# Two modulated layers with feed-forward blocks, gated convolution mixer and windowed attention

A Trainium2 kernel in Tile, and a series of changes to it. Each change is traced through the code, then its result is given.

The kernel keeps five 128-token tiles of the residual in `X` and a working copy in `Y`, and runs feed-forward, convolution and attention stages over them. Each fp32 operand of an `mm3` product is split into a high and a low float32r tile, and `mm3` adds three matmuls into one PSUM bank; weights arrive through `wload` and rotate through the slots of tags `wh` and `wl`. Attention walks 80 steps of token tile, head pair and half, tracing scores two steps ahead of the transposes and values one step behind, while `prepare` fills the next tile's `qs` and `kw`. Tile draws the semaphores from the reads and writes it sees, and `InOrder` keeps the tensor, vector and scalar engines in the order in which the code issues their work.

## The inputs

The reference program's inputs, by name, type and shape:

~~~text
x_prompt: float32 [1, 128, 1024]
x_sample: float32 [1, 512, 1024]
cache_k: float32 [1, 1, 128, 4, 64]
cache_v: float32 [1, 1, 128, 4, 64]
c: float32 [1, 1024]
c_ctx: float32 [1024]
w_mod: float32 [2, 1024, 9216]
b_mod: float32 [2, 9216]
norm_w: float32 [2, 6, 1024]
ffn_w_gate: float32 [2, 2, 1024, 2816]
ffn_w_up: float32 [2, 2, 1024, 2816]
ffn_w_down: float32 [2, 2, 2816, 1024]
cm_w_in: float32 [1, 1024, 2048]
cm_conv_w: float32 [1, 31, 512]
cm_conv_b: float32 [1, 512]
cm_conv_ln_g: float32 [1, 512]
cm_conv_ln_b: float32 [1, 512]
cm_sgu_ln_g: float32 [1, 512]
cm_sgu_ln_b: float32 [1, 512]
cm_sgu_w: float32 [1, 4, 128, 128]
cm_sgu_b: float32 [1, 4, 128]
cm_w_out: float32 [1, 1024, 1024]
attn_w_qkv: float32 [1, 1024, 1536]
attn_w_o: float32 [1, 1024, 1024]
attn_sink: float32 [1, 16]
~~~

## The kernel

This version passes the check below. Parts that the changes do not touch are left out, as marked.

~~~python
import numpy as np
import concourse.bass as bass
import concourse.tile as tile
from concourse import mybir
F32 = mybir.dt.float32
F32R = mybir.dt.float32r
BF16 = mybir.dt.bfloat16
I32 = mybir.dt.int32
AF = mybir.ActivationFunctionType
ALU = mybir.AluOpType
AX = mybir.AxisListType
P = 128
D = 1024
KC = 8
NT = 5
T = NT * P
NP = 128
NS = 512
FF = 2816
NJ = 22
CW = 31
HALF = CW // 2
SP = NP + HALF + NS
EPS = 1e-6
NEG = -1e30
PARTS = [(0, 5), (5, 10), (10, 16), (16, 22)]
GA, GB = (0, 384), (384, 640)
GROUPS = [GA, GB]
def weave(main, fill, every=3):
    fill = list(fill)
    for n, f in enumerate(main):
        f()
        if n % every == every - 1 and fill:
            fill.pop(0)()
    for f in fill:
        f()
def segs(lo, hi):
    out = []
    if lo < NP:
        out.append((lo, min(hi, NP), 0))
    if hi > NP:
        out.append((max(lo, NP), hi, 1))
    return out
MARK = lambda name: None
class InOrder:
    def __init__(self, tc, engine):
        self.tc, self.engine, self.last = tc, engine, None
    def __getattr__(self, name):
        method = getattr(self.engine, name)
        def call(*args, **kw):
            i = method(*args, **kw)
            if self.last is not None:
                self.tc.add_manual_dep(i.ins, self.last.ins.name, mybir.DependencyInfo(
                    mybir.DependencyClass.NoSync, mybir.DependencyReason.DATA), reason="order")
            self.last = i
            return i
        return call
class Core:
    def __init__(self, tc):
        nc = tc.nc
        self.tensor, self.vector, self.scalar = (InOrder(tc, e) for e in (nc.tensor, nc.vector, nc.scalar))
        self.gpsimd, self.sync = nc.gpsimd, nc.sync
class Builder:
    def __init__(self, tc, a, ctx):
        self.tc, self.nc, self.a = tc, Core(tc), a
        self.n = 0
        pool = lambda name, bufs, **kw: ctx.enter_context(tc.tile_pool(name=name, bufs=bufs, **kw))
# ... lines 68 to 76 left out
    def nm(self, s):
        self.n += 1
        return f"{s}_{self.n}"
    def const(self, shape, name, dt=F32):
        return self.cp.tile(shape, dt, tag=name, name=name)
    def act(self, dt=F32, w=T, lo=False):
        return self.actp.tile([P, w], dt, tag="actl" if lo else "acth", name=self.nm("act"))
    def pair(self, w=T):
        return self.act(F32R, w), self.act(F32R, w, lo=True)
    def w(self, width, dt=F32R, lo=False):
        return self.wp.tile([P, width], dt, tag="wl" if lo else "wh", name=self.nm("w"))
    def wpair(self, width):
        return self.w(width), self.w(width, lo=True)
    def raw(self, width):
        return self.rawp.tile([P, width], F32, tag="raw", name=self.nm("raw"))
    def tmp(self, width, dt=F32):
        return self.tmpp.tile([P, width], dt, tag="tmp", name=self.nm("tmp"))
    def sm(self, width, tag="sm", dt=F32):
        return self.smallp.tile([P, width], dt, tag=tag, name=self.nm(tag))
    def ps(self):
        return self.psp.tile([P, 512], F32, tag="ps", name=self.nm("ps"))
    def split(self, src, hi, lo):
        self.nc.scalar.activation(out=hi, in_=src, func=AF.Copy)
        self.nc.vector.tensor_tensor(out=lo, in0=src, in1=hi.bitcast(F32), op=ALU.subtract)
    def wload(self, dram, nblk, blk=P):
        n = nblk * blk
        raw = self.raw(n)
        dst = raw if len(dram.shape) == 2 else raw.rearrange("p (a b) -> p a b", a=dram.shape[1])
        self.nc.sync.dma_start(out=dst, in_=dram)
        hi, lo = self.wpair(n)
        self.split(raw, hi, lo)
        return [(hi[:, b * blk:(b + 1) * blk], lo[:, b * blk:(b + 1) * blk]) for b in range(nblk)]
    def fetch(self, key, dram, nblk, blk=P):
        if key not in self.fetched:
            self.fetched[key] = self.wload(dram, nblk, blk)
    def take(self, key, dram, nblk, blk=P):
        self.fetch(key, dram, nblk, blk)
        return self.fetched.pop(key)
    def mm3(self, out, w, x, first, last):
        mm = self.nc.tensor.matmul
        mm(out, w[0], x[0], start=first, stop=False)
        mm(out, w[0], x[1], start=False, stop=False)
        mm(out, w[1], x[0], start=False, stop=last)
    def proj(self, w, h, g):
        n = g[1] - g[0]
        ps = self.ps()
        for k in range(len(h)):
            self.mm3(ps[:, :n], w[k], tuple(t[:, g[0]:g[1]] for t in h[k]), k == 0, k == len(h) - 1)
        return ps[:, :n]
    def proj2(self, ws, h, g, inserts=None):
        n = g[1] - g[0]
        pss = [self.ps() for _ in ws]
        for k in range(KC):
            if inserts and k in inserts:
                inserts[k]()
            for ps, w in zip(pss, ws):
                self.mm3(ps[:, :n], w[k], tuple(t[:, g[0]:g[1]] for t in h[k]), k == 0, k == KC - 1)
        return [ps[:, :n] for ps in pss]
    def proj_tok(self, ps, h, w, t):
        n = len(h)
        for k in range(n):
            x = tuple(u[:, t * P:(t + 1) * P] for u in h[k])
            self.mm3(ps, x, w[k], k == 0, k == n - 1)
    def rsqrt_ops(self, ssq, scale):
        V = self.nc.vector
# ... lines 142 to 152 left out
    def rsqrt(self, ssq, scale):
        y, ops = self.rsqrt_ops(ssq, scale)
        for f in ops:
            f()
        return y
    def background(self, n):
        for _ in range(n):
            if self.bg:
                self.bg.pop(0)()
    def hi_lo(self, src, mods, c, lo, h):
        nc = self.nc
        G, shift = mods
        n = src.shape[-1]
        t = self.tmp(n)
        for s, e, cond in segs(lo, lo + n):
            nc.scalar.activation(out=t[:, s - lo:e - lo], in_=src[:, s - lo:e - lo], func=AF.Identity,
                                 scale=G[:, cond, c:c + 1], bias=shift[:, cond, c:c + 1])
        hi = h[c][0][:, lo:lo + n]
        nc.scalar.activation(out=hi, in_=t, func=AF.Copy)
        return lambda: nc.vector.tensor_tensor(out=h[c][1][:, lo:lo + n], in0=t, in1=hi.bitcast(F32), op=ALU.subtract)
    def turn(self, tiles, c):
        ps = self.ps()
        for i, t in enumerate(tiles):
            self.nc.tensor.transpose(ps[:, i * P:(i + 1) * P], self.y[t][:, c * P:(c + 1) * P], self.ident)
        return ps[:, :len(tiles) * P]
    def tail(self, last, nxt, fetches):
# ... lines 179 to 185 left out
        def sq(t, second):
            n = t + 1 if second else t
            if n not in ssq:
                ssq[n] = self.sm(2, "ssq")
            src = self.x[t] if second else self.y[t]
            junk = self.y[t] if second else self.tmp(D, BF16)
            c = 0 if second else 1
            nc.scalar.activation(out=junk, in_=src, func=AF.Square, accum_out=ssq[n][:, c:c + 1])
        def newton(n):
            lo, hi = (1, 2) if n == 0 or out else (0, 2) if n < NT else (0, 1)
            y, ops = self.rsqrt_ops(ssq.pop(n)[:, lo:hi], 1.0 / D)
            if lo == 0:
                rs["x", n - 1] = y[:, 0:1]
            if hi == 2:
                rs["y", n] = y[:, hi - lo - 1:hi - lo]
            return ops
        def resid(t):
            y, x = self.y[t], self.x[t]
            V.scalar_tensor_tensor(out=y, in0=y, scalar=rs["y", t], in1=self.ggrow[:, 1 if t else 0, :],
                                   op0=ALU.mult, op1=ALU.mult)
            V.tensor_tensor(out=x, in0=x, in1=y, op=ALU.add)
        def scale(t):
            V.tensor_scalar_mul(self.y[t], self.x[t], rs["x", t])
# ... lines 209 to 221 left out
        def products(t, inserts=()):
            ops, add = last(t)
            for n, f in enumerate(ops):
                if n < len(inserts):
                    inserts[n]()
                f()
            return add
# ... lines 229 to 232 left out
        resid(0)
        sq(0, True)
        add()
        sq(1, False)
# ... lines 237 to 239 left out
        resid(1)
        sq(1, True)
        add()
        sq(2, False)
        lows = []
        def first(c):
            lows.append(self.hi_lo(self.turn([0], c), nxt, c, 0, h))
        ops, add = last(3)
        for n, f in enumerate(ops):
            if n < 4:
                first(2 * n)
                first(2 * n + 1)
            f()
            if n == 1:
                weave(newton(2), lows)
                lows.clear()
        scale(1)
        resid(2)
        sq(2, True)
        for f in lows:
            f()
        add()
        sq(3, False)
        ops, add = last(4)
        for f in ops[:-1]:
            f()
        for f in fetches[:2]:
            f()
        weave(newton(3), [])
# ... lines 269 to 271 left out
        resid(3)
        for c in range(KC):
            if c == KC - 2:
                ops[-1]()
                add()
            low = self.hi_lo(self.turn([1, 2], c), nxt, c, P, h)
            if c == 2:
                sq(3, True)
            low()
        sq(4, False)
# ... lines 282 to 289 left out
        def rest():
            for c in range(KC):
                self.hi_lo(self.turn([3, 4], c), nxt, c, 3 * P, h)()
        return h, rest
    def mod_chunk(self, l, ch):
        nc = self.nc
        raw = self.raw(D)
        nc.sync.dma_start(out=raw, in_=self.a["wmodT"][l, ch])
        for cond in range(2):
            scr = self.tmpp.tile([P, D], BF16, tag="modscr", name=self.nm("scr"), bufs=1)
            nc.vector.tensor_tensor_reduce(out=scr, in0=raw, in1=self.cbc[:, cond, :], scale=1.0, scalar=0.0,
                                           op0=ALU.mult, op1=ALU.add,
                                           accum_out=self.mraw[l][:, cond, ch:ch + 1])
    def mod_final(self, l, slot, what):
        V = self.nc.vector
# ... lines 305 to 318 left out
    def gate_rows(self, l, slot, n):
        nc = self.nc
        cond, half = n // 2, n % 2
        dgs = []
        for i in range(4):
            dg = self.sm(P, "dg")
            nc.gpsimd.tensor_scalar_mul(dg, self.ident, self.gg[l][slot][:, cond, 4 * half + i:4 * half + i + 1])
            dgs.append(dg)
        def products():
            ps = self.ps()
            for i, dg in enumerate(dgs):
                nc.tensor.matmul(ps[:, i * P:(i + 1) * P], self.ones, dg, start=True, stop=True)
            nc.scalar.activation(out=self.ggrow[:, cond, half * 512:half * 512 + 512], in_=ps, func=AF.Copy)
        return products
    def queue_mods(self, l, slot, what):
        r = range(0, 16) if what == 0 else range(16, 24)
        for k in r:
            self.bg.append(lambda ch=24 * slot + k: self.mod_chunk(l, ch))
        last = self.bg.pop()
        self.bg.append(lambda: (last(), self.mod_final(l, slot, what)))
    def drain(self):
        while self.bg:
            self.bg.pop(0)()
    def ffn_weight(self, l, i, j, w):
        return (w, l, i, j), self.a[w][l, i, j], KC
    def glu(self, pg, pu, out, g):
        nc = self.nc
        t = self.tmp(g[1] - g[0])
        nc.scalar.activation(out=t, in_=pg, func=AF.Silu)
        nc.vector.tensor_tensor(out=t, in0=t, in1=pu, op=ALU.mult)
        self.split(t, out[0][:, g[0]:g[1]], out[1][:, g[0]:g[1]])
    def ffn(self, l, i, h, lead, nxt, fetches, started=None):
# ... lines 351 to 353 left out
        def weights(j):
            if j not in ws:
                ws[j] = [self.take(*self.ffn_weight(l, i, j, w)) for w in ("wg", "wu")]
            return ws[j]
        def unit(j, g, inserts=None):
            w = weights(j)
            if j not in gs:
                gs[j] = self.pair()
            self.glu(*self.proj2(w, h, g, inserts), gs[j], g)
# ... lines 363 to 373 left out
        for pi, (j0, j1) in enumerate(PARTS):
            wd = []
            final = pi == len(PARTS) - 1
            def wdown(half):
                return [p for j in range(j0, j1, 2) for m in [min(2, j1 - j)]
                        for p in self.wload(a["wd"][l, i, j:j + m, :, half * 512:half * 512 + 512]
                                            .rearrange("j p m -> p j m"), m, 512)]
# ... lines 381 to 397 left out
            gp = [gs.pop(j) for j in range(j0, j1)]
            def evac(ps, t, half):
                ys = self.y[t][:, half * 512:half * 512 + 512]
                if pi == 0:
                    nc.scalar.activation(out=ys, in_=ps, func=AF.Copy)
                else:
                    nc.vector.tensor_tensor(out=ys, in0=ys, in1=ps, op=ALU.add)
# ... lines 405 to 416 left out
            else:
                wd += [self.wload(a["wd"][l, i, jj], 2, 512) for jj in range(j0 + 4, j1)]
                return self.tail(self.last_products(gp, wd), nxt, fetches)
    def last_products(self, xs, ws, xsel=lambda x, t: tuple(u[:, t * P:(t + 1) * P] for u in x)):
        def last(t):
            pss = [self.ps(), self.ps()]
            def step(k):
                for half in range(2):
                    self.mm3(pss[half], xsel(xs[k], t), ws[k][half], k == 0, k == len(xs) - 1)
            def add():
                for half in range(2):
                    ys = self.y[t][:, half * 512:half * 512 + 512]
                    self.nc.vector.tensor_tensor(out=ys, in0=ys, in1=pss[half], op=ALU.add)
            return [lambda k=k: step(k) for k in range(len(xs))], add
        return last
    def conv_weight(self, c):
        return ("win", c), self.a["win"][c], KC
    def conv_gmlp(self, h, lead, nxt, fetches):
        nc, a = self.nc, self.a
        V = nc.vector
        cwt = self.cw
        conv, gcs, wcs, sh, taps = {}, {}, {}, {}, []
        def tap(n):
            for _ in range(n):
                if taps:
                    taps.pop(0)()
        def weights(c):
            if c not in wcs:
                wcs[c] = self.take(*self.conv_weight(c)), self.take(*self.conv_weight(4 + c))
            return wcs[c]
        def conv_unit(c, g, inserts=None):
            w = weights(c)
            if c not in gcs:
                gcs[c] = self.act(w=SP) if c < 2 else self.Y[:, 2560 + SP * (c - 2):2560 + SP * (c - 1)]
                nc.gpsimd.memset(gcs[c][:, NP:NP + HALF], 0.0)
            gc = gcs[c]
            pv, pg = self.proj2(w, h, g, inserts)
            t = self.tmp(g[1] - g[0])
            nc.scalar.activation(out=t, in_=pg, func=AF.Sigmoid)
            for s, e, cond in segs(*g):
                off = HALF * cond
                V.tensor_tensor(out=gc[:, off + s:off + e], in0=t[:, s - g[0]:e - g[0]],
                                in1=pv[:, s - g[0]:e - g[0]], op=ALU.mult)
        def queue_taps(c):
            gc = gcs[c]
            acc = conv[c] = self.act(w=SP)
            taps.append(lambda: V.tensor_scalar(out=acc, in0=gc, scalar1=cwt[:, c, HALF:HALF + 1],
                                                scalar2=self.cb[:, c:c + 1], op0=ALU.mult, op1=ALU.add))
            for k in range(CW):
                if k != HALF:
                    d = k - HALF
                    o0, o1 = max(0, -d), SP - max(0, d)
                    taps.append(lambda k=k, d=d, o0=o0, o1=o1: V.scalar_tensor_tensor(
                        out=acc[:, o0:o1], in0=gc[:, o0 + d:o1 + d], scalar=cwt[:, c, k:k + 1],
                        in1=acc[:, o0:o1], op0=ALU.mult, op1=ALU.add))
        NE = CW + 1
        def shifted(c):
            gc = gcs[c]
            pr = self.act(w=4 * (NP + NE - 4), lo=True).rearrange("p (q w) -> p q w", q=4)
            sa = [self.act(w=NS + NE - 4, lo=True) for _ in range(4)]
            nc.gpsimd.memset(pr, 0.0)
            for q in range(4):
                nc.gpsimd.memset(sa[q], 0.0)
                for s in range(4):
                    src = gc[32 * q:32 * q + 32, :]
                    j0 = HALF - s
                    rows = slice(32 * s, 32 * s + 32)
                    w = pr.shape[-1]
                    nc.sync.dma_start(out=pr[rows, q, j0:min(j0 + NP, w)], in_=src[:, 0:min(NP, w - j0)])
                    w = sa[q].shape[-1]
                    nc.sync.dma_start(out=sa[q][rows, j0:min(j0 + NS, w)],
                                      in_=src[:, NP + HALF:NP + HALF + min(NS, w - j0)])
            wst = self.w(D, F32, lo=True).rearrange("p (q m j) -> p q m j", q=4, j=32)
            for q in range(4):
                nc.gpsimd.tensor_tensor(out=wst[:, q], in0=self.e32.unsqueeze(1).to_broadcast([P, 8, 32]),
                                        in1=self.cws[:, c - 2, q, :].unsqueeze(2).to_broadcast([P, 8, 32]), op=ALU.mult)
            sh[c] = pr, sa, wst
        def conv_mm(c):
            pr, sa, wst = sh.pop(c)
            acc = self.act(w=SP)
            for o, n in ((NP + HALF, NS), (0, NP)):
                ps = self.ps()
                for m in range(8):
                    for q in range(4):
                        src = sa[q] if o else pr[:, q, :]
                        nc.tensor.matmul(ps[32 * q:32 * q + 32, :n], wst[:, q, m, :], src[:, 4 * m:4 * m + n],
                                         start=m == 0, stop=m == 7)
                nc.scalar.activation(out=acc[:, o:o + n], in_=ps[:, :n], func=AF.Identity, bias=self.cb[:, c:c + 1])
            conv[c] = acc
        vs = [self.Y[:, 512 * t:512 * t + 512] for t in range(NT)]
        def v_weights(half):
            return [p for kk in range(2) for p in self.wload(a["winv"][half, kk], 4, 256)]
        def v_part(half, t, wv):
            ps = self.ps()
            self.proj_tok(ps[:, :256], h, wv, t)
            nc.scalar.activation(out=vs[t][:, half * 256:half * 256 + 256], in_=ps[:, :256], func=AF.Gelu_apprx_tanh)
        MARK('conv')
        conv_unit(0, GA)
# ... lines 515 to 523 left out
        tap(5)
        conv_unit(2, GB)
        tap(4)
        self.setup_sgu()
        shifted(2)
        conv_unit(3, GA)
        tap(5)
        wv = v_weights(0)
        conv_unit(3, GB)
        tap(3)
        MARK('v')
        for t in range(NT):
            v_part(0, t, wv)
            tap(2)
        wv = v_weights(1)
        shifted(3)
        conv_mm(2)
        ag = self.sm(2 * NT, "bag").rearrange("p (t a) -> p t a", a=2)
        def stats(out, src):
            st = self.sm(6, "bst")
            V.bn_stats(out=st, in_=src)
            V.bn_aggr(out=out, in_=st)
        us = [self.act(lo=True) for _ in range(4)]
        def u_unit(c, between):
            wu = self.take(*self.conv_weight(8 + c))
            if c < 3:
                self.fetch(*self.conv_weight(9 + c))
            for g in GROUPS:
                pu = self.proj(wu, h, g)
                nc.scalar.activation(out=us[c][:, g[0]:g[1]], in_=pu, func=AF.Gelu_apprx_tanh)
                between()
        for t in range(NT):
            v_part(1, t, wv)
            tap(1)
            stats(ag[:, t, :], vs[t])
        conv_mm(3)
        rs = self.rsqrt(ag[:, :, 1], 1.0)
        MARK('u')
        def norm_v(t):
            v = vs[t]
            V.tensor_scalar(out=v, in0=v, scalar1=ag[:, t, 0:1], scalar2=rs[:, t:t + 1], op0=ALU.subtract, op1=ALU.mult)
            V.tensor_tensor(out=v, in0=v, in1=self.slng, op=ALU.mult)
            V.tensor_tensor(out=v, in0=v, in1=self.slnb, op=ALU.add)
        u_unit(0, lambda: tap(5))
        u_unit(1, lambda: tap(6))
        tap(len(taps))
        ag2 = self.sm(2 * NT, "bag").rearrange("p (t a) -> p t a", a=2)
        cps = []
        for t in range(NT):
            lo = t * P + (HALF if t else 0)
            ps = self.ps()
            for c in range(4):
                nc.tensor.transpose(ps[:, c * P:(c + 1) * P], conv[c][:, lo:lo + P], self.ident)
            cps.append(ps)
            stats(ag2[:, t, :], ps)
        rs2 = self.rsqrt(ag2[:, :, 1], 1.0)
        cn = []
        for t in range(NT):
            n = self.cnp(t)
            V.tensor_scalar(out=n, in0=cps[t], scalar1=ag2[:, t, 0:1], scalar2=rs2[:, t:t + 1],
                            op0=ALU.subtract, op1=ALU.mult)
            cn.append(n)
        todo = list(range(NT))
        u_unit(2, lambda: norm_v(todo.pop(0)))
        u_unit(3, lambda: norm_v(todo.pop(0)))
        norm_v(todo.pop(0))
        MARK('cln')
        for t in range(NT):
            ps = self.ps()
            for c in range(4):
                nc.tensor.transpose(ps[:, c * P:(c + 1) * P], cn[t][:, c * P:(c + 1) * P], self.ident)
            for c in range(4):
                nc.scalar.activation(out=conv[c][:, t * P:(t + 1) * P], in_=ps[:, c * P:(c + 1) * P], func=AF.Silu,
                                     scale=self.clng[:, c:c + 1], bias=self.clnb[:, c:c + 1])
        ap = []
        for c in range(4):
            ap.append(self.pair())
            self.split(conv[c][:, :T], *ap[c])
        MARK('mix')
        bp = []
        for c in range(4):
            pair = self.pair()
            for g in GROUPS:
                n = g[1] - g[0]
                ps = self.ps()
                for t in range(g[0] // P, g[1] // P):
                    o = t * P - g[0]
                    nc.tensor.matmul(ps[:, o:o + P], vs[t][:, c * P:(c + 1) * P], self.sguw[:, c, :],
                                     start=True, stop=True)
                t = self.tmp(n)
                V.tensor_tensor(out=t.rearrange("p (b q) -> p b q", q=P), in0=ps[:, :n].rearrange("p (b q) -> p b q", q=P),
                                in1=self.sgub[:, c, :].unsqueeze(1).to_broadcast([P, n // P, P]), op=ALU.add)
                V.tensor_tensor(out=t, in0=t, in1=us[c][:, g[0]:g[1]], op=ALU.mult)
                self.split(t, pair[0][:, g[0]:g[1]], pair[1][:, g[0]:g[1]])
            bp.append(pair)
        MARK('wb')
        self.first_products(a["wout"], ap[:2])
        for n in range(4):
            self.gate_rows(0, 1, n)()
        wa = [self.wload(a["wout"][k], 2, 512) for k in range(2, KC)]
        return self.tail(self.last_products(ap[2:] + bp, wa), nxt, fetches)
    def cnp(self, t):
        return self.Y[:, 2560 + 512 * t:3072 + 512 * t]
    def first_products(self, dram, xs, xsel=lambda x, t: tuple(u[:, t * P:(t + 1) * P] for u in x)):
        for half in range(2):
            w = self.wload(dram[0:2, :, half * 512:half * 512 + 512].rearrange("j p m -> p j m"), 2, 512)
            for t in range(NT):
                ps = self.ps()
                for k in range(2):
                    self.mm3(ps, xsel(xs[k], t), w[k], k == 0, k == 1)
                self.nc.scalar.activation(out=self.y[t][:, half * 512:half * 512 + 512], in_=ps, func=AF.Copy)
    def att_weight(self, i):
        return ("qk", i), self.a["wqkv"][i], KC
    def rope(self, s):
        nc = self.nc
        ps = self.ps().rearrange("p (t q) -> p t q", q=P)
        nc.tensor.matmul(ps, self.rot, s, start=True, stop=True)
        t = self.tmp(NS).rearrange("p (t q) -> p t q", q=P)
        nc.vector.tensor_tensor(out=t, in0=ps, in1=self.rsin, op=ALU.mult)
        nc.vector.tensor_tensor(out=s, in0=s, in1=self.rcos, op=ALU.mult)
        nc.vector.tensor_tensor(out=s, in0=s, in1=t, op=ALU.add)
    def attention(self, h, lead, nxt, fetches):
        nc, a = self.nc, self.a
        V = nc.vector
        wts = {}
        Q = self.Y.rearrange("p (t i q) -> p t i q", i=KC, q=P)
        ks = [self.act() for _ in range(2)]
        def dest(i):
            return Q[:, :, i, :] if i < 8 else ks[i - 8].rearrange("p (t q) -> p t q", q=P)
        def weights(i):
            if i not in wts:
                wts[i] = self.take(*self.att_weight(i))
            return wts[i]
        def evac(ps, i, g):
            nc.scalar.activation(out=dest(i)[:, g[0] // P:g[1] // P, :], in_=ps.rearrange("p (t q) -> p t q", q=P),
                                 func=AF.Copy, scale=0.125 if i < 8 else 1.0)
        def unit(i, g):
            evac(self.proj(weights(i), h, g), i, g)
        def unit2(i, j, g, inserts=None):
            for ps, n in zip(self.proj2([weights(i), weights(j)], h, g, inserts), (i, j)):
                evac(ps, n, g)
# ... lines 665 to 667 left out
        self.setup_att()
        unit2(8, 9, GB)
        for i in range(2):
            nc.sync.dma_start(out=a["o_k"][:, i, :], in_=ks[i][:, 0:NP])
        weights(2)
        unit(0, GB)
        self.rope(dest(8)[:, 1:, :])
        unit(1, GB)
        self.rope(dest(9)[:, 1:, :])
        kp = []
        for i in range(2):
            kp.append(self.pair())
            self.split(ks[i], *kp[-1])
        wv = [p for kk in range(2) for p in self.wload(a["wqkvv"][kk], 4, 256)]
        for n in range(2, 8):
            unit(n, GA)
            self.rope(dest(n - 2)[:, 1:, :])
            if n < 7:
                weights(n + 1)
            unit(n, GB)
        for t in range(NT):
            ps = self.ps()
            self.proj_tok(ps[:, :256], h, wv, t)
            nc.scalar.activation(out=self.vtok[t], in_=ps[:, :256], func=AF.Copy)
            if t < 2:
                self.rope(dest(6 + t)[:, 1:, :])
        vs = self.vtok
        nc.sync.dma_start(out=a["o_v"], in_=vs[0])
        MARK('heads')
        steps = [(t, i, e) for t in range(NT) for i in range(KC) for e in range(2)]
        qs, kw, sc, st, pos, op = {}, {}, {}, {}, {}, {}
        def window(t):
            if t == 0:
                return 0, P, 0
            return max(t - 1, 1) * P, min(t + 2, 5) * P, P
        def prepare(t):
            w0, w1, nctx = window(t)
            qs[t], kw[t] = self.wpair(D), self.wpair(D)
            st[t] = tuple(self.sm(16, n) for n in ("nmx", "ssum"))
            q, (hi, lo) = self.y[t], qs[t]
            yield lambda: nc.scalar.activation(out=hi, in_=q, func=AF.Copy)
            yield lambda: V.tensor_tensor(out=lo, in0=q, in1=hi.bitcast(F32), op=ALU.subtract)
            for n in range(2):
                dst = kw[t][n].rearrange("p (c k) -> p c k", c=2)
                if nctx:
                    yield lambda n=n, dst=dst: nc.scalar.activation(
                        out=dst[:, :, :P], func=AF.Copy,
                        in_=self.ctxk[:, 256 * n:256 * n + 256].rearrange("p (c k) -> p c k", c=2))
                for c in range(2):
                    yield lambda n=n, c=c, dst=dst: nc.scalar.activation(
                        out=dst[:, c, nctx:nctx + w1 - w0], in_=kp[c][n][:, w0:w1], func=AF.Copy)
        def scores(m):
            t, i, e = steps[m]
            w0, w1, nctx = window(t)
            nk = nctx + w1 - w0
            r = slice(64 * e, 64 * e + 64)
            qh, ql = (u[r, i * P:(i + 1) * P] for u in qs[t])
            o = (i // 4) * 512
            kh, kl = (u[r, o:o + nk] for u in kw[t])
            ps = self.ps()
            mm = nc.tensor.matmul
            masks = []
            if t > 1:
                masks.append((nctx, 0))
            if 0 < t < 4:
                masks.append((nk - P, 1))
            out = ps[:, :nk]
            mm(out, qh, kh, start=True, stop=False)
            mm(out, qh, kl, start=False, stop=False)
            mm(out, ql, kh, start=False, stop=not masks)
            if len(masks) == 2:
                mm(ps[:, P:].rearrange("p (a b) -> p a b", b=P)[:, ::2, :], self.identr,
                   self.maskr.rearrange("p (a b) -> p a b", a=2), start=False, stop=True)
            elif masks:
                (off, k), = masks
                mm(ps[:, off:off + P], self.identr, self.maskr[:, k * P:(k + 1) * P], start=False, stop=True)
            mx = self.sm(1, "mx")
            V.reduce_max(out=mx, in_=ps[:, :nk], axis=AX.X)
            nm, ssum = st[t]
            c = 2 * i + e
            V.scalar_tensor_tensor(out=nm[:, c:c + 1], in0=mx, scalar=-1.0, in1=self.nsink[:, c:c + 1],
                                   op0=ALU.mult, op1=ALU.min)
            def exp():
                p = self.tmp(nk)
                nc.scalar.activation(out=p, in_=ps[:, :nk], func=AF.Exp, bias=nm[:, c:c + 1],
                                     accum_out=ssum[:, c:c + 1])
                sc[m] = p
            return exp
        def transposes(m):
            p = sc[m]
            nk = p.shape[-1]
            pt = self.ps()
            for kk in range(nk // P):
                nc.tensor.transpose(pt[:, kk * P:(kk + 1) * P], p[:, kk * P:(kk + 1) * P], self.ident)
            pts = self.tmp(nk)
            if m % 2 == 0:
                nc.scalar.activation(out=pts, in_=pt[:, :nk], func=AF.Copy)
            else:
                V.tensor_copy(pts, pt[:, :nk])
            sc[m] = pts
        def values(m):
            t, i, e = steps[m]
            w0, w1, nctx = window(t)
            pts = sc.pop(m)
            hf = i // 4
            if (t, hf) not in pos:
                pos[t, hf] = self.ps()
            o = (2 * (i % 4) + e) * 64
            hv = (2 * (i // 4) + e) * 64
            vl = ([self.vctx] if nctx else []) + [vs[k] for k in range(w0 // P, w1 // P)]
            for n, vt in enumerate(vl):
                nc.tensor.matmul(pos[t, hf][:, o:o + 64], pts[:, n * P:(n + 1) * P], vt[:, hv:hv + 64],
                                 start=n == 0, stop=n == len(vl) - 1)
            if i % 4 == 3 and e == 1:
                nm, ssum = st[t]
                c = slice(8 * hf, 8 * hf + 8)
                es = self.sm(8, "es")
                V.tensor_tensor(out=es, in0=nm[:, c], in1=self.nsink[:, c], op=ALU.subtract)
                nc.scalar.activation(out=es, in_=es, func=AF.Exp)
                V.tensor_tensor(out=es, in0=es, in1=ssum[:, c], op=ALU.add)
                V.reciprocal(es, es)
                ob = self.tmpp.tile([P, 512], F32, tag="modscr", name=self.nm("ob"), bufs=1)
                V.tensor_tensor(out=ob.rearrange("p (a b) -> p a b", a=8),
                                in0=pos.pop((t, hf)).rearrange("p (a b) -> p a b", a=8),
                                in1=es.unsqueeze(2).to_broadcast([P, 8, 64]), op=ALU.mult)
                return lambda: outs(t, hf, ob)
        def outs(t, hf, ob):
            ps = self.ps()
            for n in range(4):
                nc.tensor.transpose(ps[:, n * P:(n + 1) * P], ob[:, n * P:(n + 1) * P], self.ident)
            op[t, hf] = self.pair(512)
            self.split(ps, *op[t, hf])
        later, extra = {}, []
        n = len(steps)
        for f in prepare(0):
            f()
        scores(0)()
        scores(1)()
        for m in range(n + 3):
            if m < n and m % 16 == 2 and steps[m][0] < NT - 1:
                extra = list(prepare(steps[m][0] + 1))
            exp = scores(m + 2) if m + 2 < n else None
            if m < n:
                transposes(m)
            if exp:
                exp()
            if extra:
                extra.pop(0)()
            if 0 < m <= n:
                f = values(m - 1)
                if f:
                    later[m + 2] = f
            if m in later:
                later.pop(m)()
        def xsel(k, t):
            return tuple(u[:, (k % 4) * P:(k % 4 + 1) * P] for u in op[t, k // 4])
        MARK('wo')
        self.first_products(a["wo"], [0, 1], xsel)
        for q in range(4):
            self.gate_rows(1, 1, q)()
        wa = [self.wload(a["wo"][k], 2, 512) for k in range(2, KC)]
        return self.tail(self.last_products(list(range(2, KC)), wa, xsel), nxt, fetches)
    def setup(self):
        nc, a = self.nc, self.a
        ld = nc.gpsimd.dma_start
        X = self.const([P, NT, D], "X")
        self.Y = self.const([P, NT * D], "Y")
        self.x = [X[:, t, :] for t in range(NT)]
        self.y = [self.Y[:, t * D:(t + 1) * D] for t in range(NT)]
        ccol = self.const([P, KC, 2], "ccol")
        nc.sync.dma_start(out=ccol, in_=a["ccol"])
        self.ident = self.const([P, P], "ident")
        nc.sync.dma_start(out=self.ident, in_=a["ident"])
        for t in range(NT):
            nc.sync.dma_start(out=self.x[t], in_=a["x"][t])
        self.csil = self.w(KC * 32, F32).rearrange("p (k n) -> p k n", k=KC)
        nc.vector.memset(self.csil, 0.0)
        nc.scalar.activation(out=self.csil[:, :, 0:2], in_=ccol, func=AF.Silu)
        self.sel = self.const([P, 2], "sel")
        nc.gpsimd.dma_start(out=self.sel, in_=a["sel"])
        self.bmod = self.const([P, 2, 72], "bmod")
        ld(out=self.bmod, in_=a["bmod"])
        self.normw = self.const([P, 2, 6, 8], "normw")
        ld(out=self.normw, in_=a["normw"])
        self.ones = self.const([P, P], "ones")
        nc.vector.memset(self.ones, 1.0)
        self.mraw = [self.const([P, 2, 72], f"mraw{l}") for l in range(2)]
        mk = lambda s: [[self.const([P, 2, 8], f"{s}{l}{i}") for i in range(3)] for l in range(2)]
        self.shift, self.G, self.gg = mk("sh"), mk("G"), mk("gg")
        self.ggrow = self.const([P, 2, D], "ggrow")
    def setup_cbc(self):
        nc, a = self.nc, self.a
        self.cbc = self.cp.tile([P, 2, D], F32, tag="big", name="cbc")
        for i in range(2):
            nc.gpsimd.dma_start(out=self.cbc[:, i, :], in_=a["crow"][i:i + 1, :].to_broadcast([P, D]))
        nc.scalar.activation(out=self.cbc, in_=self.cbc, func=AF.Silu)
    def start(self):
        nc, a = self.nc, self.a
        V = nc.vector
        mods = self.G[0][0], self.shift[0][0]
        ssq = self.sm(NT, "ssq")
        for t in range(NT):
            nc.scalar.activation(out=self.y[t], in_=self.x[t], func=AF.Square, accum_out=ssq[:, t:t + 1])
        r = self.rsqrt(ssq, 1.0 / D)
        for t in range(NT):
            if t % 2:
                nc.scalar.activation(out=self.y[t], in_=self.x[t], func=AF.Copy, scale=r[:, t:t + 1])
            else:
                V.tensor_scalar_mul(self.y[t], self.x[t], r[:, t:t + 1])
        raws, W = {}, {}
        def mod_load(c):
            for i in range(2):
                for hf in range(2):
                    u = raws[c, i, hf] = self.act(w=512, lo=i == 1)
                    nc.sync.dma_start(out=u, in_=a["wmod0"][8 * i + c, :, hf * 512:hf * 512 + 512])
        def mod_mm(c):
            ps = self.ps()
            for i in range(2):
                for n in range(2):
                    for q in range(4):
                        k = 4 * n + q
                        u = raws.pop((c, i, n)) if q == 3 else raws[c, i, n]
                        nc.tensor.matmul(ps[32 * q:32 * q + 32, i * P:(i + 1) * P], self.csil[:, k, :],
                                         u[:, q * P:(q + 1) * P], start=n == 0, stop=n == 1)
            part = self.tmp(2 * P)
            V.tensor_copy(part, ps[:, :2 * P])
            ps = self.ps()
            for i in range(2):
                nc.tensor.matmul(ps[:, 2 * i:2 * i + 2], part[:, i * P:(i + 1) * P], self.sel, start=True, stop=True)
            V.tensor_scalar_add(self.shift[0][0][:, :, c], ps[:, 0:2], self.bmod[:, 0, c:c + 1])
            t = self.sm(2, "mf")
            V.tensor_scalar(out=t, in0=ps[:, 2:4], scalar1=self.bmod[:, 0, 8 + c:9 + c], scalar2=1.0,
                            op0=ALU.add, op1=ALU.add)
            V.tensor_scalar_mul(self.G[0][0][:, :, c], t, self.normw[:, 0, 0, c:c + 1])
        h = [self.pair() for _ in range(KC)]
        names = [(w, j) for j in range(2) for w in ("wg", "wu")]
        us = [("wg", 0, GA), ("wu", 0, GA), ("wg", 0, GB), ("wu", 0, GB), ("wg", 1, GA), ("wu", 1, GA)]
        acc = {}
        def mul(c):
            for u in us:
                w, j, g = u
                if u not in acc:
                    acc[u] = self.ps()
                self.mm3(acc[u][:, :g[1] - g[0]], W[w, j][c], tuple(v[:, g[0]:g[1]] for v in h[c]), c == 0, c == KC - 1)
# ... lines 912 to 940 left out
        def mk(shape, name, src):
            t = self.const(shape, name)
            ld(out=t, in_=src)
            return t
# ... lines 945 to 962 left out
    def setup_att(self):
        nc, a = self.nc, self.a
        ld = nc.gpsimd.dma_start
        big = self.cp.tile([P, 2 * D], F32, tag="big", name="attc")
# ... lines 967 to 993 left out
        def ffn_first(l, i):
            return [lambda j=j, w=w: self.fetch(*self.ffn_weight(l, i, j, w)) for j in range(2) for w in ("wg", "wu")]
# ... lines 996 to 1007 left out
def build(tc, a):
    from contextlib import ExitStack
    with ExitStack() as ctx:
        Builder(tc, a, ctx).program()
def layout(x_prompt, x_sample, cache_k, cache_v, c, c_ctx, w_mod, b_mod, norm_w,
# ... lines 1013 to 1015 left out
    A = np.asarray
    C = np.ascontiguousarray
# ... lines 1018 to 1028 left out
    def kxm(w):
        *b, K, M = w.shape
        n = len(b)
        w = w.reshape(*b, K // P, P, M // P, P)
        w = w.transpose(*range(n), n + 2, n + 1, n, n + 3)
        return C(w.reshape(*b, M // P, P, K))
# ... lines 1035 to 1043 left out
    f["e32"] = np.tile(np.eye(32, dtype=np.float32), (4, 1))
# ... lines 1045 to 1081 left out
OUTS = {"o_x": (NT, P, D), "o_k": (P, 2, P), "o_v": (P, 256)}
def unlayout(r):
    y = np.asarray(r["o_x"]).reshape(T, D)
    k = np.asarray(r["o_k"]).transpose(2, 1, 0).reshape(1, 1, P, 4, 64)
    v = np.asarray(r["o_v"]).reshape(1, 1, P, 4, 64)
    C = np.ascontiguousarray
    return C(y[None, :NP]), C(y[None, NP:]), C(k), C(v)
def kernel(**inputs):
# ... lines 1090 to 1093 left out
    aps = {k: nc.dram_tensor(k, v.shape, mybir.dt.from_np(v.dtype), kind="ExternalInput").ap()
           for k, v in arrays.items()}
    for k, s in OUTS.items():
        aps[k] = nc.dram_tensor(k, s, F32, kind="ExternalOutput").ap()
# ... lines 1098 to 1102 left out
~~~

## The check

Each version is built for the chip and then run in the instruction-level simulator with its race detector on. The run must end, and the outputs must be finite and agree with the reference within bounds. A version can fail by a data race (a PSUM bank conflict among them), a semaphore race, a deadlock, NaN or inf, wrong values, a read of memory that it has not written, or a refusal by the build. The simulator fills memory that was never written with NaN and refuses most reads of bytes that still belong to an earlier tile. Tile gives a tile its slot at its first write; tiles of one tag take their slots in the order in which the code first writes them, while other ready work may be reordered; a deadlock over slots is found when the kernel is built.

## Change 1, to the kernel above

~~~diff
--- before.py
+++ after.py
@@ -702,20 +702,20 @@
             return max(t - 1, 1) * P, min(t + 2, 5) * P, P
         def prepare(t):
             w0, w1, nctx = window(t)
-            qs[t], kw[t] = self.wpair(D), self.wpair(D)
+            qs[t] = self.wpair(D)
+            if t:
+                kw[t] = self.wpair(D)
             st[t] = tuple(self.sm(16, n) for n in ("nmx", "ssum"))
-            q, (hi, lo) = self.y[t], qs[t]
-            yield lambda: nc.scalar.activation(out=hi, in_=q, func=AF.Copy)
-            yield lambda: V.tensor_tensor(out=lo, in0=q, in1=hi.bitcast(F32), op=ALU.subtract)
-            for n in range(2):
+            for n in range(2 if t else 0):
                 dst = kw[t][n].rearrange("p (c k) -> p c k", c=2)
-                if nctx:
-                    yield lambda n=n, dst=dst: nc.scalar.activation(
-                        out=dst[:, :, :P], func=AF.Copy,
-                        in_=self.ctxk[:, 256 * n:256 * n + 256].rearrange("p (c k) -> p c k", c=2))
+                nc.gpsimd.dma_start(out=dst[:, :, :P],
+                                  in_=self.ctxk[:, 256 * n:256 * n + 256].rearrange("p (c k) -> p c k", c=2))
                 for c in range(2):
-                    yield lambda n=n, c=c, dst=dst: nc.scalar.activation(
-                        out=dst[:, c, nctx:nctx + w1 - w0], in_=kp[c][n][:, w0:w1], func=AF.Copy)
+                    nc.gpsimd.dma_start(out=dst[:, c, nctx:nctx + w1 - w0], in_=kp[c][n][:, w0:w1])
+            for hf in range(2):
+                q, hi, lo = (u[:, hf * 512:hf * 512 + 512] for u in (self.y[t], *qs[t]))
+                yield lambda q=q, hi=hi: nc.scalar.activation(out=hi, in_=q, func=AF.Copy)
+                yield lambda q=q, hi=hi, lo=lo: V.tensor_tensor(out=lo, in0=q, in1=hi.bitcast(F32), op=ALU.subtract)
         def scores(m):
             t, i, e = steps[m]
             w0, w1, nctx = window(t)
@@ -723,7 +723,7 @@
             r = slice(64 * e, 64 * e + 64)
             qh, ql = (u[r, i * P:(i + 1) * P] for u in qs[t])
             o = (i // 4) * 512
-            kh, kl = (u[r, o:o + nk] for u in kw[t])
+            kh, kl = (u[r, o:o + nk] for u in kw[t]) if t else (u[r, 0:P] for u in kp[i // 4])
             ps = self.ps()
             mm = nc.tensor.matmul
             masks = []
~~~

The change fills `kw` by DMAs from the gpsimd queue, issued when `prepare` runs, splits the queries in two halves, and lets tile 0's scores read `kp` directly. Two things are to be checked: whether the DMAs leave in `kw` the values the activation copies wrote, and whether `kw`, now first written before `qs`, gets its `wh` and `wl` slots without a circular wait.

For every tile after the first, `window(t)` returns 128 as `nctx`, so the context copy is always wanted, and the DMAs name the same sources and destination columns as the activations. The destination is F32R; the Trainium skill's DMA page says that a float32r destination always casts and that only GpSimd's queue casts, and that is the queue used. Tile makes the score matmuls wait for these writes. `kw[0]` held only columns 0 to 127 of `kp[i // 4]`, which tile 0's scores now read directly. The next tile's four query closures are popped at m = 16t+2 to 16t+5, ahead of its first scores at 16t+14.

`wa` is six `wload` pairs, all read in `last(3)` and again in `last(4)`, so `wh` and `wl` have at least six slots each. A `qs` pair and a `kw` pair each take one slot of each tag, so two adjoining tiles take four of each. Older `qs`, `kw` and weight tiles are read by matmuls earlier in tensor order and by the vector subtractions that form their own `lo` halves, and neither needs anything from the new `kw`; the `setup_att` tiles that attention goes on reading take one more slot of each tag, which still fits in six. No wait closes into a circle.

Verdict: it passes the check.

Result: the version passed the check.

## Change 2, to the kernel above

~~~diff
--- before.py
+++ after.py
@@ -617,7 +617,8 @@
                 self.split(t, pair[0][:, g[0]:g[1]], pair[1][:, g[0]:g[1]])
             bp.append(pair)
         MARK('wb')
-        self.first_products(a["wout"], ap[:2])
+        for f in self.first_products(a["wout"], ap[:2]):
+            f()
         for n in range(4):
             self.gate_rows(0, 1, n)()
         wa = [self.wload(a["wout"][k], 2, 512) for k in range(2, KC)]
@@ -625,13 +626,14 @@
     def cnp(self, t):
         return self.Y[:, 2560 + 512 * t:3072 + 512 * t]
     def first_products(self, dram, xs, xsel=lambda x, t: tuple(u[:, t * P:(t + 1) * P] for u in x)):
-        for half in range(2):
-            w = self.wload(dram[0:2, :, half * 512:half * 512 + 512].rearrange("j p m -> p j m"), 2, 512)
-            for t in range(NT):
-                ps = self.ps()
-                for k in range(2):
-                    self.mm3(ps, xsel(xs[k], t), w[k], k == 0, k == 1)
-                self.nc.scalar.activation(out=self.y[t][:, half * 512:half * 512 + 512], in_=ps, func=AF.Copy)
+        ws = [self.wload(dram[0:2, :, half * 512:half * 512 + 512].rearrange("j p m -> p j m"), 2, 512)
+              for half in range(2)]
+        def part(t, half):
+            ps = self.ps()
+            for k in range(2):
+                self.mm3(ps, xsel(xs[k], t), ws[half][k], k == 0, k == 1)
+            self.nc.scalar.activation(out=self.y[t][:, half * 512:half * 512 + 512], in_=ps, func=AF.Copy)
+        return [lambda t=t, half=half: part(t, half) for t in range(NT) for half in range(2)]
     def att_weight(self, i):
         return ("qk", i), self.a["wqkv"][i], KC
     def rope(self, s):
@@ -679,20 +681,21 @@
             kp.append(self.pair())
             self.split(ks[i], *kp[-1])
         wv = [p for kk in range(2) for p in self.wload(a["wqkvv"][kk], 4, 256)]
+        vs = self.vtok
+        def v_tile(t):
+            ps = self.ps()
+            for k in range(KC):
+                yield lambda k=k: self.mm3(ps[:, :256], tuple(u[:, t * P:(t + 1) * P] for u in h[k]), wv[k],
+                                           k == 0, k == KC - 1)
+            yield lambda: nc.scalar.activation(out=vs[t], in_=ps[:, :256], func=AF.Copy)
+            if t == 0:
+                nc.sync.dma_start(out=a["o_v"], in_=vs[0])
         for n in range(2, 8):
             unit(n, GA)
             self.rope(dest(n - 2)[:, 1:, :])
             if n < 7:
                 weights(n + 1)
-            unit(n, GB)
-        for t in range(NT):
-            ps = self.ps()
-            self.proj_tok(ps[:, :256], h, wv, t)
-            nc.scalar.activation(out=self.vtok[t], in_=ps[:, :256], func=AF.Copy)
-            if t < 2:
-                self.rope(dest(6 + t)[:, 1:, :])
-        vs = self.vtok
-        nc.sync.dma_start(out=a["o_v"], in_=vs[0])
+                unit(n, GB)
         MARK('heads')
         steps = [(t, i, e) for t in range(NT) for i in range(KC) for e in range(2)]
         qs, kw, sc, st, pos, op = {}, {}, {}, {}, {}, {}
@@ -702,12 +705,14 @@
             return max(t - 1, 1) * P, min(t + 2, 5) * P, P
         def prepare(t):
             w0, w1, nctx = window(t)
-            qs[t], kw[t] = self.wpair(D), self.wpair(D)
+            qs[t] = self.wpair(D)
+            if t:
+                kw[t] = self.wpair(D)
             st[t] = tuple(self.sm(16, n) for n in ("nmx", "ssum"))
             q, (hi, lo) = self.y[t], qs[t]
             yield lambda: nc.scalar.activation(out=hi, in_=q, func=AF.Copy)
             yield lambda: V.tensor_tensor(out=lo, in0=q, in1=hi.bitcast(F32), op=ALU.subtract)
-            for n in range(2):
+            for n in range(2 if t else 0):
                 dst = kw[t][n].rearrange("p (c k) -> p c k", c=2)
                 if nctx:
                     yield lambda n=n, dst=dst: nc.scalar.activation(
@@ -723,7 +728,7 @@
             r = slice(64 * e, 64 * e + 64)
             qh, ql = (u[r, i * P:(i + 1) * P] for u in qs[t])
             o = (i // 4) * 512
-            kh, kl = (u[r, o:o + nk] for u in kw[t])
+            kh, kl = (u[r, o:o + nk] for u in kw[t]) if t else (u[r, 0:P] for u in kp[i // 4])
             ps = self.ps()
             mm = nc.tensor.matmul
             masks = []
@@ -797,32 +802,50 @@
                 nc.tensor.transpose(ps[:, n * P:(n + 1) * P], ob[:, n * P:(n + 1) * P], self.ident)
             op[t, hf] = self.pair(512)
             self.split(ps, *op[t, hf])
+        def xsel(k, t):
+            return tuple(u[:, (k % 4) * P:(k % 4 + 1) * P] for u in op[t, k // 4])
         later, extra = {}, []
         n = len(steps)
+        fill = [f for t in range(1, NT) for f in v_tile(t)]
         for f in prepare(0):
             f()
+        unit(7, GB)
         scores(0)()
+        self.rope(dest(6)[:, 1:, :])
         scores(1)()
+        for f in v_tile(0):
+            f()
+        self.rope(dest(7)[:, 1:, :])
         for m in range(n + 3):
-            if m < n and m % 16 == 2 and steps[m][0] < NT - 1:
+            if m == 12:
+                extra = list(prepare(1))
+            if m > 16 and m % 16 == 2 and m < n and steps[m][0] < NT - 1:
                 extra = list(prepare(steps[m][0] + 1))
+            if m == n - 14:
+                fill, every = self.first_products(a["wo"], [0, 1], xsel), 1
             exp = scores(m + 2) if m + 2 < n else None
+            for _ in range(3 if m < 16 else 1):
+                if fill and (m < 16 or m % 2 or m > n - 6):
+                    fill.pop(0)()
             if m < n:
                 transposes(m)
             if exp:
                 exp()
-            if extra:
-                extra.pop(0)()
+            for _ in range(2):
+                if extra:
+                    extra.pop(0)()
             if 0 < m <= n:
                 f = values(m - 1)
                 if f:
                     later[m + 2] = f
             if m in later:
                 later.pop(m)()
-        def xsel(k, t):
-            return tuple(u[:, (k % 4) * P:(k % 4 + 1) * P] for u in op[t, k // 4])
+            if m == 16:
+                while fill:
+                    fill.pop(0)()
         MARK('wo')
-        self.first_products(a["wo"], [0, 1], xsel)
+        while fill:
+            fill.pop(0)()
         for q in range(4):
             self.gate_rows(1, 1, q)()
         wa = [self.wload(a["wo"][k], 2, 512) for k in range(2, KC)]
~~~

The change makes `first_products` return closures, which both callers run, and interleaves the value projections and the first output products with the attention steps. Two things are to be checked: whether `prepare(1)`, started at `m == 12`, has written all that `scores(16)` reads of `qs[1]` and `kw[1]`, and whether each `first_products` part follows the write of its `op[t, 0]` and the last query read of `y[t]`.

`prepare(1)` yields eight closures: query `hi`, query `lo`, then for `n` = 0 the context copy and two `kp` copies, then the same three for `n` = 1. Two are popped per iteration, after `exp()`. So m = 12 issues the first two and m = 13 the next two. At m = 14, `exp = scores(m + 2) if m + 2 < n else None` traces `scores(16)` before that iteration's pops. Its queries are written, and so are columns 0 to 383 of `kw[1][0]`, which is `kh`. `kl` is the same columns of `kw[1][1]`, first written by the sixth closure, later in m = 14. `mm(out, qh, kl, start=False, stop=False)` therefore has no writer before it, and Tile has nothing to order it behind.

The output parts are popped at m = 67, 69, 71, 73 and then 75 to 80. `outs` writes `op[4, 0]` at m = 74, before that tile's parts at 79 and 80, and `y[4]` was last read as a query at m = 50. That place holds.

The simulator refuses the read of `kw[1][1]`, whose bytes still belong to an earlier tile; a chip would use those stale bytes as keys.

Verdict: it reads memory that it has not written, or goes out of bounds.

Result: the version read memory that it had not written, or went out of bounds.

~~~text
RuntimeError: Attempt to read data for sbuf tensor w_2644_16580 (id: 2018) accessed memory that's potentially conflicting with
  - w_2549_16138 (line 87, 
~~~

## Change 3, to the kernel above

~~~diff
--- before.py
+++ after.py
@@ -625,13 +625,14 @@
     def cnp(self, t):
         return self.Y[:, 2560 + 512 * t:3072 + 512 * t]
     def first_products(self, dram, xs, xsel=lambda x, t: tuple(u[:, t * P:(t + 1) * P] for u in x)):
-        for half in range(2):
-            w = self.wload(dram[0:2, :, half * 512:half * 512 + 512].rearrange("j p m -> p j m"), 2, 512)
-            for t in range(NT):
-                ps = self.ps()
-                for k in range(2):
-                    self.mm3(ps, xsel(xs[k], t), w[k], k == 0, k == 1)
-                self.nc.scalar.activation(out=self.y[t][:, half * 512:half * 512 + 512], in_=ps, func=AF.Copy)
+        ws = [self.wload(dram[0:2, :, half * 512:half * 512 + 512].rearrange("j p m -> p j m"), 2, 512)
+              for half in range(2)]
+        def part(t, half):
+            ps = self.ps()
+            for k in range(2):
+                self.mm3(ps, xsel(xs[k], t), ws[half][k], k == 0, k == 1)
+            self.nc.scalar.activation(out=self.y[t][:, half * 512:half * 512 + 512], in_=ps, func=AF.Copy)
+        return [lambda t=t, half=half: part(t, half) for t in range(NT) for half in range(2)]
     def att_weight(self, i):
         return ("qk", i), self.a["wqkv"][i], KC
     def rope(self, s):
@@ -679,20 +680,21 @@
             kp.append(self.pair())
             self.split(ks[i], *kp[-1])
         wv = [p for kk in range(2) for p in self.wload(a["wqkvv"][kk], 4, 256)]
+        vs = self.vtok
+        def v_tile(t):
+            ps = self.ps()
+            for k in range(KC):
+                yield lambda k=k: self.mm3(ps[:, :256], tuple(u[:, t * P:(t + 1) * P] for u in h[k]), wv[k],
+                                           k == 0, k == KC - 1)
+            yield lambda: nc.scalar.activation(out=vs[t], in_=ps[:, :256], func=AF.Copy)
+            if t == 0:
+                nc.sync.dma_start(out=a["o_v"], in_=vs[0])
         for n in range(2, 8):
             unit(n, GA)
             self.rope(dest(n - 2)[:, 1:, :])
             if n < 7:
                 weights(n + 1)
-            unit(n, GB)
-        for t in range(NT):
-            ps = self.ps()
-            self.proj_tok(ps[:, :256], h, wv, t)
-            nc.scalar.activation(out=self.vtok[t], in_=ps[:, :256], func=AF.Copy)
-            if t < 2:
-                self.rope(dest(6 + t)[:, 1:, :])
-        vs = self.vtok
-        nc.sync.dma_start(out=a["o_v"], in_=vs[0])
+                unit(n, GB)
         MARK('heads')
         steps = [(t, i, e) for t in range(NT) for i in range(KC) for e in range(2)]
         qs, kw, sc, st, pos, op = {}, {}, {}, {}, {}, {}
@@ -702,12 +704,14 @@
             return max(t - 1, 1) * P, min(t + 2, 5) * P, P
         def prepare(t):
             w0, w1, nctx = window(t)
-            qs[t], kw[t] = self.wpair(D), self.wpair(D)
+            qs[t] = self.wpair(D)
+            if t:
+                kw[t] = self.wpair(D)
             st[t] = tuple(self.sm(16, n) for n in ("nmx", "ssum"))
             q, (hi, lo) = self.y[t], qs[t]
             yield lambda: nc.scalar.activation(out=hi, in_=q, func=AF.Copy)
             yield lambda: V.tensor_tensor(out=lo, in0=q, in1=hi.bitcast(F32), op=ALU.subtract)
-            for n in range(2):
+            for n in range(2 if t else 0):
                 dst = kw[t][n].rearrange("p (c k) -> p c k", c=2)
                 if nctx:
                     yield lambda n=n, dst=dst: nc.scalar.activation(
@@ -723,7 +727,7 @@
             r = slice(64 * e, 64 * e + 64)
             qh, ql = (u[r, i * P:(i + 1) * P] for u in qs[t])
             o = (i // 4) * 512
-            kh, kl = (u[r, o:o + nk] for u in kw[t])
+            kh, kl = (u[r, o:o + nk] for u in kw[t]) if t else (u[r, 0:P] for u in kp[i // 4])
             ps = self.ps()
             mm = nc.tensor.matmul
             masks = []
@@ -797,32 +801,50 @@
                 nc.tensor.transpose(ps[:, n * P:(n + 1) * P], ob[:, n * P:(n + 1) * P], self.ident)
             op[t, hf] = self.pair(512)
             self.split(ps, *op[t, hf])
+        def xsel(k, t):
+            return tuple(u[:, (k % 4) * P:(k % 4 + 1) * P] for u in op[t, k // 4])
         later, extra = {}, []
         n = len(steps)
+        fill = [f for t in range(1, NT) for f in v_tile(t)]
         for f in prepare(0):
             f()
+        unit(7, GB)
         scores(0)()
+        self.rope(dest(6)[:, 1:, :])
         scores(1)()
+        for f in v_tile(0):
+            f()
+        self.rope(dest(7)[:, 1:, :])
         for m in range(n + 3):
-            if m < n and m % 16 == 2 and steps[m][0] < NT - 1:
+            if m == 12:
+                extra = list(prepare(1))
+            if m > 16 and m % 16 == 2 and m < n and steps[m][0] < NT - 1:
                 extra = list(prepare(steps[m][0] + 1))
+            if m == n - 14:
+                fill, every = self.first_products(a["wo"], [0, 1], xsel), 1
             exp = scores(m + 2) if m + 2 < n else None
+            for _ in range(3 if m < 16 else 1):
+                if fill and (m < 16 or m % 2 or m > n - 6):
+                    fill.pop(0)()
             if m < n:
                 transposes(m)
             if exp:
                 exp()
-            if extra:
-                extra.pop(0)()
+            for _ in range(2):
+                if extra:
+                    extra.pop(0)()
             if 0 < m <= n:
                 f = values(m - 1)
                 if f:
                     later[m + 2] = f
             if m in later:
                 later.pop(m)()
-        def xsel(k, t):
-            return tuple(u[:, (k % 4) * P:(k % 4 + 1) * P] for u in op[t, k // 4])
+            if m == 16:
+                while fill:
+                    fill.pop(0)()
         MARK('wo')
-        self.first_products(a["wo"], [0, 1], xsel)
+        while fill:
+            fill.pop(0)()
         for q in range(4):
             self.gate_rows(1, 1, q)()
         wa = [self.wload(a["wo"][k], 2, 512) for k in range(2, KC)]
~~~

The change makes `first_products` return closures instead of issuing its products, and interleaves the value projections and the first output products with the attention steps. Two things are to be checked: whether `prepare(1)`, started at `m == 12`, has written all that `scores(16)` reads of `qs[1]` and `kw[1]`, and whether every caller of `first_products`, `conv_gmlp` included, runs the closures before `tail` adds to `y`.

At m = 12 `extra` receives eight closures: two for the queries, three for `kw[1][0]`, three for `kw[1][1]`. The pops stand after `exp()`, two per iteration, so four closures have been issued when m = 14 begins. That iteration first traces `scores(16)`, which reads `qs[1]`, then `kw[1][0]` in columns 0 to 383, all written by those four, and `kw[1][1]` in the same columns. The first writer of `kw[1][1]` is the sixth closure, popped later in m = 14; the `kp` columns follow at m = 15. The `kl` matmul reads a tile with no earlier write, in bytes that still belong to another tile.

In `attention` the final `while fill:` empties the list before `tail`. `conv_gmlp` still has `self.first_products(a["wout"], ap[:2])` and drops the list, so no part runs there, and `tail` adds to the `vs` and `cn` values left in `Y`. That is a second fault, but those bytes are written and finite, so only the comparison after the run could show it. The read of `kw[1][1]` stops the run before that.

Verdict: it reads memory that it has not written, or goes out of bounds.

Result: the version read memory that it had not written, or went out of bounds.

~~~text
RuntimeError: Attempt to read data for sbuf tensor w_2634_16500 (id: 2018) accessed memory that's potentially conflicting with
  - w_2539_16058 (line 87, 
~~~
